# A change to a kernel

A Trainium2 kernel in raw Bass. Each change is traced through the code before it is run; then its result is given, and at the end why.

## The inputs

From the reference program:

~~~python
D_MODEL = 1024
BATCH = 1
SEQ = 256
DEPTH = 1
GRID_W = 64
CTX_LEN = 256
N_MIXERS = 2
N_HEADS = 16
HEAD_DIM = D_MODEL // N_HEADS
NA_MAX_ROWS = 8
NA_COLS = 16
POOL_SIZES = (2, 4, 8, 16)
N_POOL_GROUPS = len(POOL_SIZES)
POOL_GROUP_DIM = D_MODEL // N_POOL_GROUPS
N_EXPERTS = 32
TOP_K = 4
D_EXPERT = D_MODEL
SWIGLU_LIMIT = 7.0
SWIGLU_ALPHA = 1.702
RMS_EPS = 1e-6
N_ATTN_LAYERS = (DEPTH + N_MIXERS - 1) // N_MIXERS
N_POOL_LAYERS = DEPTH // N_MIXERS
kernel_name = 'hybrid_natten_pool_moe_dit'
_drawn_inputs = setup_inputs
def setup_inputs(seed: int = 0) -> dict:
    key = jax.random.key(seed)
    ks = jax.random.split(key, 20)
    f32 = jnp.float32
    D = D_MODEL
    nrm = lambda k, shape, s: jax.random.normal(k, shape, f32) * s
    return {
        'x': nrm(ks[0], (BATCH, SEQ, D), 1.0),
        'c': nrm(ks[1], (BATCH, D), 1.0),
        'ctx': nrm(ks[2], (BATCH, CTX_LEN, D), 1.0),
        'c_ctx': nrm(ks[3], (D,), 1.0),
        'ada_w': nrm(ks[4], (DEPTH, D, 6 * D), 0.5 * D ** -0.5),
        'ada_b': nrm(ks[5], (DEPTH, 6 * D), 0.02),
        'norm_g': 1.0 + nrm(ks[6], (DEPTH, 4, D), 0.05),
        'na_w_qkv': nrm(ks[7], (N_ATTN_LAYERS, D, 3 * D), D ** -0.5),
        'na_w_o': nrm(ks[8], (N_ATTN_LAYERS, D, D), D ** -0.5),
        'na_rpb': nrm(ks[9], (N_ATTN_LAYERS, N_HEADS, 2 * NA_MAX_ROWS - 1, 2 * NA_COLS - 1), 0.1),
        'pool_w': nrm(ks[10], (N_POOL_LAYERS, N_POOL_GROUPS, POOL_GROUP_DIM, POOL_GROUP_DIM), POOL_GROUP_DIM ** -0.5),
        'pool_b': nrm(ks[11], (N_POOL_LAYERS, N_POOL_GROUPS, POOL_GROUP_DIM), 0.02),
        'pool_scale': 1.0 + nrm(ks[12], (N_POOL_LAYERS, D), 0.1),
        'moe_w_router': nrm(ks[13], (DEPTH, D, N_EXPERTS), D ** -0.5),
        'moe_b_router': nrm(ks[14], (DEPTH, N_EXPERTS), 0.01),
        'moe_w_up': nrm(ks[15], (DEPTH, N_EXPERTS, D, 2 * D_EXPERT), D ** -0.5),
        'moe_b_up': nrm(ks[16], (DEPTH, N_EXPERTS, 2 * D_EXPERT), 0.02),
        'moe_w_down': nrm(ks[17], (DEPTH, N_EXPERTS, D_EXPERT, D), D_EXPERT ** -0.5),
        'moe_b_down': nrm(ks[18], (DEPTH, N_EXPERTS, D), 0.02),
    }
def setup_inputs(seed=0):
    import zlib
    import numpy as np
    out = dict(_drawn_inputs(seed))
    spreads = {}
    factors = {'na_rpb': 4.332, 'moe_b_up': 8.0, 'moe_b_down': 8.0, 'moe_b_router': 2.778}
    for name, (base, spread) in spreads.items():
        noise = np.random.default_rng([zlib.crc32(name.encode()), seed]).standard_normal(out[name].shape)
        drawn = base * np.exp(spread * noise) if base else spread * noise
        out[name] = __import__('jax').numpy.asarray(drawn.astype(out[name].dtype))
    for name, factor in factors.items():
        out[name] = (out[name] * factor).astype(out[name].dtype)
    return out
~~~

## The kernel

This version passes the check below. Parts that the changes do not touch are left out, as marked.

~~~python
from contextlib import ExitStack
import concourse.bass as bass
import numpy as np
from concourse import mybir
from concourse.alu_op_type import AluOpType as ALU
F32 = mybir.dt.float32
F32R = mybir.dt.float32r
BF16 = mybir.dt.bfloat16
I32 = mybir.dt.int32
ACT = mybir.ActivationFunctionType
AX = mybir.AxisListType
P = 128
D = 1024
TOK = 256
CTX = 256
KC = D // P
# ... lines 17 to 35 left out
HALF = 512
# ... lines 37 to 39 left out
ADA0_CHUNKS = ((0, 1), (2, 3), (5, 6), (8, 9))
# ... lines 41 to 46 left out
def build(nc, x, c, ctx_in, c_ctx, ada_w, ada_b, norm_g, w_qkv, w_o, rpb, w_router, b_router,
          w_up, b_up, w_down, b_down, out):
    with ExitStack() as st:
# ... lines 50 to 54 left out
        def sem(name):
            return st.enter_context(nc.semaphore(name))
        pair = [st.enter_context(nc.psum_tensor(f"pair{i}", [P, 2, HALF], F32)) for i in range(4)]
        bank = [pair[i // 2][:, i % 2, :] for i in range(8)]
# ... lines 59 to 61 left out
        tokens = sb("tokens", [P, 4, D])
        extra = sb("extra", [P, 3 * D])
# ... lines 64 to 77 left out
        v_round = also("v_round", [P, 4 * D])
        v_mem = sb("v_mem", [P, 4 * D])
# ... lines 80 to 97 left out
        late_high = also("late_high", [P, 4 * D])
        late = sb("late", [P, 4 * D])
        for i in range(4):
            mod_high.append(also("mod_high", [P, D]) if i == 3 else late_high[:, D * i:D * i + D])
            mod.append(sb("mod", [P, D]) if i == 3 else late[:, D * i:D * i + D])
# ... lines 103 to 106 left out
        gain_high, gain = late_high[:, 3 * D:4 * D], late[:, 3 * D:4 * D]
        adab = sb("adab", [P, 3, HALF])
        pT_high = also("pT_high", [P, 1024])
        pT_mem = sb("pT_mem", [P, 1024])
        probsT = hT_mem[:, 2048:4096].rearrange("p (u k t) -> p u k t", u=4, k=4)
        wtmp = pT_mem[:, 0:2 * GRID_W].rearrange("p (i c) -> p i c", i=2)
        grow = pT_mem[0:2 * KC, 640:768]
        crow, csig = pT_mem[0:2 * KC, 768:896], pT_mem[0:2 * KC, 896:1024]
        small = pT_mem[:, 0:12 * E].rearrange("p (i e) -> p i e", e=E)
        pick = pT_mem[:, 384:512].rearrange("p (t s) -> p t s", t=2)
        gT = pT_mem[0:E, 768:768 + TOK]
        comb = pT_mem[:, 512:768].rearrange("p (t a s) -> p t a s", t=2, a=2)
        w_high = [pT_high[:, :], gain_high]
        ident = sb("ident", [P, P])
        ones = sb("ones", [P, P])
        before = sb("before", [P, P])
        sel = sb("sel", [P, 2, P])
        pmod = sb("pmod", [P, 1])
        slot_no = sb("slot_no", [P, 2, SLOTS])
        qcol = sb("qcol", [P, 1])
        wmask = sb("wmask", [P, GRID_W])
        neghalf = sb("neghalf", [P, 1])
        condT = sb("condT", [P, KC, 32])
        gcol = sb("gcol", [P, 2 * KC])
        ada_rows = sb("ada_rows", [2 * KC, P])
        scol, hcol = sb("scol", [P, 4, 2, 2]), sb("hcol", [P, 4, 2, 2])
        ssq = sb("ssq", [P, 4])
        ssq2 = sb("ssq2", [P, 2, 2])
        ssq3 = sb("ssq3", [P, 2])
        ssq4 = sb("ssq4", [P, 2])
        ms = sb("ms", [P, 8, 2])
        rstd = sb("rstd", [P, 8, 2])
        nmax = sb("nmax", [P, 2, 2])
        psum_p = sb("psum_p", [P, 2, 2])
        rinv = sb("rinv", [P, 2, 2])
        wr = sb("wr", [P, KC, E])
        br = sb("br", [P, E])
        bup = ring[0:E, (ADA2 + 8) % RING, :]
        xe = hT_mem[:, 0:HALF]
        bup_parts = adab[:, 0:2, :].rearrange("p g n -> p (g n)").bitcast(BF16)[0:3 * E, :]
        bup_part = hT_mem[0:E, 2048:3072].bitcast(BF16)
        bdown = extra[0:E, 2048:3072]
        rank_e, gate_e2 = small[:, 6:8, :], small[:, 4:6, :]
        tables = hT_mem[:, 1024:2048]
        rT, count, first = tables[0:E, 0:TOK], tables[0:E, 259:260], tables[0:E, 260:261]
        classes = tables[0:E, 264:266]
        heavy, small_one, my_turn, twice, over, done = (tables[0:E, a:a + 1] for a in range(264, 270))
        middle_turn, heavy_lead, chosen_turn, upto, left, small_lead, at_half = (tables[0:E, a:a + 1] for a in range(272, 279))
        more = tables[0:E, 280:283]
        owner_fixed, owner_over, base_over, base_fixed = (tables[0:E, a:a + NCOL] for a in (704, 768, 832, 896))
        owner, base, place, inside = (tables[0:E, a:a + NCOL] for a in (320, 384, 448, 512))
        owner3 = tables[0:3 * E, 576:576 + NCOL]
        bsel = tables[0:3 * E, 640:640 + SLOTS // 2].bitcast(BF16)
        gate_slot = sb("gate_slot", [P, 1])
        zeros = sb("zeros", [1, P + HALF], BF16)
        rank_col = sb("rank_col", [P, 2, NCOL])
        gate_col = sb("gate_col", [P, 2, NCOL])
        block_no = sb("block_no", [E, NCOL])
        whose_i = sb("whose_i", [1, NCOL], I32)
        total_i = sb("total_i", [1, 1], I32)
        turn = sb("turn", [E, NCOL])
        turn_rank = sb("turn_rank", [E, NCOL])
        middle, last_one, number = sb("middle", [E, 1]), sb("last_one", [E, 1]), sb("number", [E, 1])
        slot_in = [sem(f"slot_in{i}") for i in range(RING)]
        expert_in = [sem(f"expert_in{j}") for j in range(PER)]
        last_in = sem("last_in")
        ring_free = sem("ring_free")
        split_step, x_split, ctx_high, ctx_split = sem("split_step"), sem("x_split"), sem("ctx_high"), sem("ctx_split")
        w_split, split_used = sem("w_split"), sem("split_used")
        in_g0, gcol_ready, cols_ready = sem("in_g0"), sem("gcol_ready"), sem("cols_ready")
        rowsT_done, mod_dve, mod_act = sem("rowsT_done"), sem("mod_dve"), sem("mod_act")
        in_c, in_adab, in_x, in_ctx = sem("in_c"), sem("in_adab"), sem("in_x"), sem("in_ctx")
        in_router, in_gain, in_res = sem("in_router"), sem("in_gain"), sem("in_res")
        in_bdown, in_bup, out_done = sem("in_bdown"), sem("in_bup"), sem("out_done")
        in_bias = [sem(f"in_bias{i}") for i in range(BIAS_SLOTS)]
        pool_step = sem("pool_step")
        consts = sem("consts")
        dve_step = sem("dve_step")
        adab_zero = sem("adab_zero")
        c_sig, c_silu, c_T, cond_ready = sem("c_sig"), sem("c_silu"), sem("c_T"), sem("cond_ready")
        rows_ready, bc_done = sem("rows_ready"), sem("bc_done")
        bc_dve, bc_act = sem("bc_dve"), sem("bc_act")
        ssq_ready, ms_ready, rstd_ready = sem("ssq_ready"), sem("ms_ready"), sem("rstd_ready")
        mod_ready, tr_done, tr_act = sem("mod_ready"), sem("tr_done"), sem("tr_act")
        proj_done, proj_act, proj_dve = sem("proj_done"), sem("proj_act"), sem("proj_dve")
        bias_ready, bias_used = sem("bias_ready"), sem("bias_used")
        s_done, max_ready, exp_ready = sem("s_done"), sem("max_ready"), sem("exp_ready")
        sum_inv, prob_ready, pT_done, pT_ready = sem("sum_inv"), sem("prob_ready"), sem("pT_done"), sem("pT_ready")
        o_done, o_ready = sem("o_done"), sem("o_ready")
        wo_done, x1_ready, h2_ready = sem("wo_done"), sem("x1_ready"), sem("h2_ready")
        in_rows, colsT_done, wr_ready, logit0_done, logit0_ready = sem("in_rows"), sem("colsT_done"), sem("wr_ready"), sem("logit0_done"), sem("logit0_ready")
        x1T_done, x1T_ready, logit_done = sem("x1T_done"), sem("x1T_ready"), sem("logit_done")
        part_logit_done, part_logit_ready = sem("part_logit_done"), sem("part_logit_ready")
        mx_used = sem("mx_used")
        exp_gate_in, exp_gate = sem("exp_gate_in"), sem("exp_gate")
        mask_ready, gates_ready, rank_done = sem("mask_ready"), sem("gates_ready"), sem("rank_done")
        gT_done, gT_ready = sem("gT_done"), sem("gT_ready")
        counts_done, blocks_ready, first_done = sem("counts_done"), sem("blocks_ready"), sem("first_done")
        owner_ready, rT_done, rT_ready, tables_done = sem("owner_ready"), sem("rT_done"), sem("rT_ready"), sem("tables_done")
        tables_ready, rank_ready, bsel_ready, bup_split = sem("tables_ready"), sem("rank_ready"), sem("bsel_ready"), sem("bup_split")
        xe_ready, xeT_done = sem("xe_ready"), sem("xeT_done")
        pick_ready, comb_ready = sem("pick_ready"), sem("comb_ready")
        gather_done, xT_ready, combT_done, combT_ready = sem("gather_done"), sem("xT_ready"), sem("combT_done"), sem("combT_ready")
        glu_done, glu_ready, lin_ready = sem("glu_done"), sem("glu_ready"), sem("lin_ready")
        sig_ready, pre_ready, act_ready = sem("sig_ready"), sem("pre_ready"), sem("act_ready")
        aT_low, aT_high, aT_dve, aT_act = sem("aT_low"), sem("aT_high"), sem("aT_dve"), sem("aT_act")
        y_ready, y_split, slot_gates = sem("y_ready"), sem("y_split"), sem("slot_gates")
        lin_done, y_done = sem("lin_done"), sem("y_done")
        heavy_ready, heavy_counted, over_ready = sem("heavy_ready"), sem("heavy_counted"), sem("over_ready")
        part_done, acc_done = sem("part_done"), sem("acc_done")
        gated, fin_ready = sem("gated"), sem("fin_ready")
        def chunk_here(eng, n):
            twice = any(n % RING in chunks for chunks in ADA0_CHUNKS)
            eng.wait_ge(slot_in[n % RING], 16 * (n // RING + 1 + twice))
        def expert_chunk_here(eng, p, j):
            eng.wait_ge(expert_in[j], p * 16 + 16)
        def slot_of(n):
            return (n + 8) % RING
        def tiles(b):
            rows = HALF_SLOTS if isinstance(b, int) and b < FIXED and PLACE_OF[b] in HALVES else SLOTS
            return P // rows, rows, D * rows // P
        def expert_chunk(p, j):
            i = (PER * p + j) % BUFS
            if i == 0:
                return kT_mem[:, :]
            if i == 1:
                return tokens[:, :, :].rearrange("p a d -> p (a d)")
            if i == 8:
                return late[:, :]
            return ring[:, 2 * i - 4:2 * i - 2, :].rearrange("p s n -> p (s n)")
        def proj_here(eng, i):
            if i % 8 == 7:
                eng.wait_ge(split_used, i + 1)
            else:
                eng.wait_ge(proj_done, KC // 2 + i - 8 + 1 - (i - 8) // 8)
        def q_bank(b):
            return bank[Q_BANK + b][:, :]
        def step_chunk(s):
            return (QQ[s // 2] if s < KC else KK + (s - KC) // 2)
        def step_columns(s):
            return slot_of(step_chunk(s)), slice(D * (s % 2), D * (s % 2) + D)
        def token_rows(src):
# ... lines 249 to 261 left out
        def wpair(n, i):
            return ring[:, slot_of(n + i // 2), D * (i % 2):D * (i % 2) + D]
# ... lines 264 to 283 left out
        def _(sp):
# ... lines 285 to 287 left out
            def source(n):
                if n in QQ:
                    return qkv_2k[QQ.index(n), :, :, 0:D]
                if n < ADA1:
                    what = 1 + (n - KK) // 4
                    return qkv_2k[(n - KK) % 4, :, :, D * what:D * what + D]
# ... lines 294 to 298 left out
            def load_modulation(x, i):
                n = ADA0_CHUNKS[x][i]
                rows = ada_w[0].rearrange("(i k p) n -> i p k n", p=P, k=4)[i]
                for kind in range(2):
                    c0 = D * kind + TOK * x
# ... lines 304 to 313 left out
            for x_ in range(3):
                load_modulation(x_, 0)
                load_modulation(x_, 1)
                load(QQ[x_])
# ... lines 318 to 365 left out
            with sp.Fori(FIXED, last_block) as b:
# ... lines 367 to 371 left out
                for half, landed in enumerate((expert_in[PER - 1], last_in)):
                    n = slice(2 * D * half, 2 * D * half + 2 * D)
# ... lines 374 to 382 left out
        def _(pool):
# ... lines 384 to 403 left out
                            pattern=[[1, P]], channel_multiplier=-1).then_inc(consts, 1)
            def powers(k, cols):
                pool.wait_ge(ms_ready, k + 1)
                g.tensor_tensor(rstd[:, k, 0:cols], ms[:, k, 0:cols], neghalf[:, 0:1].to_broadcast([P, cols]),
                                ALU.pow).then_inc(rstd_ready, 1)
            powers(0, 2)
            pool.wait_ge(consts, 9)
            pool.wait_ge(rstd_ready, 1)
            for j in range(2):
                pool.wait_ge(pool_step, 2 + j)
                g.iota(qcol[64 * j:64 * j + 64, :], [[0, 1]], base=GRID_W - 1, channel_multiplier=-1,
                       allow_small_or_imprecise_dtypes=True).then_inc(pool_step, 1)
            pool.wait_ge(pool_step, 4)
            g.iota(wmask[:, :], [[1, GRID_W]], base=0, channel_multiplier=0,
                   allow_small_or_imprecise_dtypes=True).then_inc(pool_step, 1)
            pool.wait_ge(pool_step, 5)
            g.tensor_scalar(qcol[:, :], qcol[:, :], -float(WIN // 2), 0.0, ALU.add, ALU.max).then_inc(pool_step, 1)
            pool.wait_ge(pool_step, 6)
            g.tensor_scalar(qcol[:, :], qcol[:, :], float(GRID_W - WIN), 0.0, ALU.min, ALU.add).then_inc(pool_step, 1)
            pool.wait_ge(pool_step, 7)
            g.tensor_scalar(wmask[:, :], wmask[:, :], qcol[:, 0:1], None, ALU.subtract).then_inc(pool_step, 1)
            pool.wait_ge(pool_step, 8)
            g.tensor_scalar(wtmp[:, 0, :], wmask[:, :], 0.0, NEG, ALU.is_lt, ALU.mult).then_inc(pool_step, 1)
            g.tensor_scalar(wtmp[:, 1, :], wmask[:, :], float(WIN - 1), NEG, ALU.is_gt, ALU.mult).then_inc(pool_step, 1)
            pool.wait_ge(pool_step, 10)
            g.tensor_tensor(wmask[:, :], wtmp[:, 0, :], wtmp[:, 1, :], ALU.add).then_inc(pool_step, 1)
            pool.wait_ge(pool_step, 11)
            powers(1, 2)
            pool.dma_start(wr[:, :, :], w_router[0].rearrange("(k p) e -> p k e", p=P)).then_inc(in_router, 16)
            pool.dma_start(br[:, :], b_router[0:1, :].to_broadcast([P, E])).then_inc(in_router, 16)
            for j in range(4):
                pool.wait_ge(ctx_high, j + 1)
                g.tensor_tensor(hT_low[:, 2 * j:2 * j + 2, TOK:2 * TOK], hT[:, 2 * j:2 * j + 2, TOK:2 * TOK],
                                h_high[j][:, :, TOK:2 * TOK], ALU.subtract).then_inc(ctx_split, 1)
            def gain_row(i):
                if i == 1:
                    pool.wait_ge(split_used, 24)
                else:
                    pool.wait_ge(bc_dve, 2 * i - 2)
                pool.dma_start(gain, norm_g[0][i:i + 1, :].to_broadcast([P, D])).then_inc(in_gain, 16)
            def mask_bias(h):
                s = h % BIAS_SLOTS
                pool.wait_ge(in_bias[s], 32 * (h // BIAS_SLOTS + 1))
                rows8 = bias[:, s, :].rearrange("p (i c) -> p i c", c=GRID_W)
                g.tensor_tensor(rows8, rows8, wmask[:, :].unsqueeze(1).to_broadcast([P, BIAS_ROWS, GRID_W]),
                                ALU.add).then_inc(bias_ready, 1)
            for h in range(BIAS_SLOTS):
                mask_bias(h)
            gain_row(1)
            for m in range(DUOS):
                pool.wait_ge(sum_inv, m + 1)
                for j in range(2):
                    pr = probs[2 * (m % 2) + j]
                    g.tensor_scalar(pr, pr, rinv[:, m % 2, j:j + 1], 1.0, ALU.mult, ALU.mult).then_inc(prob_ready, 1)
                if m in MASK_AT:
                    mask_bias(BIAS_SLOTS + MASK_AT.index(m))
                if m == BC_AT[3] + 1:
                    gain_row(2)
            gain_row(3)
            for k in range(2, 6):
                powers(k, 1)
            powers(6, 1)
            powers(7, 1)
        @block.scalar
        def _(sc):
            s = nc.scalar
            sc.dma_start(crow[0:KC, :], c.rearrange("a (k p) -> (a k) p", p=P)).then_inc(in_c, 16)
# ... lines 471 to 491 stand in the diff
            def take_tokens(i):
                sc.wait_ge(tr_done, i + 1)
                t, k0 = i // 2, 4 * (i % 2)
                s.activation(hT[:, k0:k0 + 4, P * t:P * t + P], bank[TR_BANK[i]][:, :].rearrange("p (k t) -> p k t", k=4),
                             ACT.Copy).then_inc(tr_act, 1)
            def modulate_odd(part, chunks):
                for k in chunks:
                    h = hT[:, k, TOK * part:TOK * part + TOK]
                    s.activation(h, h, ACT.Identity, bias=hcol[:, ada_row(k), ada_group(k), part:part + 1],
                                 scale=scol[:, ada_row(k), ada_group(k), part:part + 1]).then_inc(mod_act, 1)
            sc.wait_ge(in_x, 16)
            squares(0)
            squares(1)
            for i in range(4):
                take_tokens(i)
            sc.wait_ge(tr_act, 4)
            sc.wait_ge(cols_ready, 4)
            modulate_odd(0, (1,))
            sc.wait_ge(cols_ready, 8)
            modulate_odd(0, (3,))
            sc.wait_ge(in_ctx, 16)
            squares(2)
            squares(3)
            for x_ in range(2, 4):
                sc.wait_ge(cols_ready, 4 * x_ + 4)
                modulate_odd(0, (2 * x_ + 1,))
            for i in range(4, 8):
                take_tokens(i)
            sc.wait_ge(tr_act, 8)
            modulate_odd(1, range(1, KC, 2))
            for b in range(0, KC // 2, 2):
                sc.wait_ge(proj_done, b + 1)
                s.activation(two_rows(b), backwards(q_bank(b)), ACT.Copy, scale=HD ** -0.5).then_inc(proj_act, 1)
            for i in range(8, 24, 2):
                proj_here(sc, i)
                if i < 16:
                    s.activation(kT[:, i - 8, :], bank[i % 8][:, :], ACT.Copy).then_inc(proj_act, 1)
                else:
                    s.activation(v[:, (i - 16) // 2, 0:HALF], bank[i % 8][:, :], ACT.Copy).then_inc(proj_act, 1)
            def take_shift2(i):
                sc.wait_ge(bc_done, 2 + i + 1)
                s.activation(shift2[:, HALF * i:HALF * i + HALF], bank[7][:, :], ACT.Copy).then_inc(bc_act, 1)
            def softmax_exp(m):
                sc.wait_ge(max_ready, m + 1)
                if m >= 2:
                    sc.wait_ge(pT_done, m - 1)
                for j in range(2):
                    s.activation(probs[2 * (m % 2) + j], pair[m % 2][:, j, :], ACT.Exp, bias=nmax[:, m % 2, j:j + 1],
                                 accum_out=psum_p[:, m % 2, j:j + 1]).then_inc(exp_ready, 1)
            def take_probsT(m):
                sc.wait_ge(pT_done, m + 1)
                if m >= 2:
                    sc.wait_ge(o_done, m - 1)
                a = 2 * (m % 2)
                s.activation(probsT[:, a:a + 2, :, :].rearrange("p u k t -> p (u k t)"),
                             pair[2][:, :, :].rearrange("p u c -> p (u c)"), ACT.Copy).then_inc(pT_ready, 1)
            def turn_rows(g, first_row):
                sc.wait_ge(rows_ready, g + 4)
                for j in range(2):
                    row = first_row + 32 * j
                    k = KC * (g - 1) + 4 * j
                    sc.dma_start(ada_rows[k:k + 4, :], adab[row:row + 1, g, :].rearrange("a (m p) -> a m p", p=P)).then_inc(in_rows, 16)
            for m in range(DUOS):
                softmax_exp(m)
                if m == BC_AT[1]:
                    turn_rows(1, 64)
                if m == ADA2_AT + 3:
# ... lines 559 to 612 left out
            def block_step(b, is_first=False):
# ... lines 614 to 619 left out
                s.activation(sig, glu, ACT.Sigmoid, scale=ALPHA).then_inc(sig_ready, 1)
# ... lines 621 to 624 left out
                take_xT(b + 1)
                sc.wait_ge(y_done, b + 1)
                sc.wait_ge(slot_gates, b + 1)
                if not is_first:
                    sc.wait_ge(part_done, b * 4 + 4)
                s.activation(y_high, bank[2][:, :], ACT.Copy, scale=gate_slot[:, 0:1]).then_inc(y_ready, 1)
            block_step(0, is_first=True)
            last_block = number_of_blocks(sc)
            with sc.Fori(1, last_block) as b:
                block_step(b)
            for t in range(2):
                if t == 0:
                    sc.wait_ge(part_done, last_block * 4 + 2)
                else:
                    sc.wait_ge(acc_done, last_block * 4 + 2)
                sc.wait_ge(ssq_ready, 10 + t)
                s.activation(junk, carried_rows if t == 0 else acc[:, t, :], ACT.Square,
                             accum_out=ssq4[:, t:t + 1]).then_inc(ssq_ready, 1)
        @block.vector
        def _(ve):
            d = nc.vector
            steps = [0]
            def step(ins):
                ins.then_inc(dve_step, 1)
                steps[0] += 1
                ve.wait_ge(dve_step, steps[0])
            d.memset(adab[:, :, :], 0.0).then_inc(adab_zero, 1)
            d.memset(condT[:, :, :], 0.0).then_inc(cond_ready, 1)
            ve.wait_ge(c_sig, 1)
            d.tensor_tensor(csig, csig, crow, ALU.mult).then_inc(c_silu, 1)
            ve.wait_ge(pool_step, 2)
            ve.wait_ge(consts, 9)
            d.tensor_scalar(sel[:, 0, :], ones[:, :], 1.0, pmod[:, 0:1], ALU.subtract, ALU.is_equal)
            step(d.tensor_scalar(sel[:, 1, :], ones[:, :], pmod[:, 0:1], None, ALU.is_equal))
            def make_turns():
                d.memset(turn[:, FIXED + 1:NCOL], -1.0)
                d.memset(turn_rank[:, :], 0.0)
                middles = [p for p in range(2, E) if p not in TWICE and p not in HALVES]
                turns = {0: 0, 1: 1} | {p: 2 + i for i, p in enumerate(list(TWICE) + middles + list(HALVES))}
                b = 0
                while b <= FIXED:
                    end = b + 1
                    if PLACE_OF[b] in TWICE:
                        end = b + 2
                        d.memset(turn[:, b:end], float(turns[PLACE_OF[b]]))
                    else:
                        while end <= FIXED and turns[PLACE_OF[end]] - end == turns[PLACE_OF[b]] - b:
                            end += 1
                        d.tensor_scalar(turn[:, b:end], block_no[:, b:end], float(turns[PLACE_OF[b]] - b), None, ALU.add)
                    b = end
                d.tensor_scalar(number[:, :], pmod[0:E, :], 1.0, None, ALU.add)
                d.tensor_scalar(last_one[:, :], pmod[0:E, :], float(SECOND), None, ALU.is_equal)
                step(d.tensor_scalar(middle[:, :], pmod[0:E, :], float(SECOND), None, ALU.is_lt))
                for p in TWICE:
                    b = PLACE_OF.index(p) + 1
                    d.memset(turn_rank[:, b:b + 1], -float(SLOTS))
                step(d.scalar_tensor_tensor(middle[:, :], pmod[0:E, :], 0.0, middle[:, :], ALU.is_gt, ALU.mult))
            make_turns()
            def mean_squares(k, src, cols):
                d.tensor_scalar(ms[:, k, 0:cols], src, 1.0 / D, EPS, ALU.mult, ALU.add).then_inc(ms_ready, 1)
            def norm_tokens(part):
                ve.wait_ge(ssq_ready, 2 * part + 2)
                mean_squares(part, ssq[:, 2 * part:2 * part + 2], 2)
                ve.wait_ge(rstd_ready, part + 1)
                for t in range(2 * part, 2 * part + 2):
                    d.tensor_scalar(tokens[:, t, :], tokens[:, t, :], rstd[:, part, t % 2:t % 2 + 1], None,
                                    ALU.mult).then_inc(mod_ready, 1)
# ... lines 692 to 703 stand in the diff
                ve.wait_ge(rowsT_done, x_ + 1)
                cols = bank[2 + x_ % 2][:, n].rearrange("p (j s) -> p j s", j=4)
                gains = gcol[:, 2 * x_:2 * x_ + 2]
                for part in range(2):
                    d.scalar_tensor_tensor(scol[:, x_, :, part], cols[:, 2:4, part], 1.0, gains, ALU.add, ALU.mult).then_inc(cols_ready, 1)
                    d.tensor_copy(hcol[:, x_, :, part], cols[:, 0:2, part]).then_inc(cols_ready, 1)
                ve.wait_ge(cols_ready, 4 * x_ + 4)
            def modulate_even(part, chunks):
                for k in chunks:
                    h = hT[:, k, TOK * part:TOK * part + TOK]
                    d.tensor_scalar(h, h, scol[:, ada_row(k), ada_group(k), part:part + 1],
                                    hcol[:, ada_row(k), ada_group(k), part:part + 1], ALU.mult, ALU.add).then_inc(mod_dve, 1)
            def split_x(j):
                ve.wait_ge(mod_dve, j + 1)
                ve.wait_ge(mod_act, j + 1)
                h = hT[:, 2 * j:2 * j + 2, 0:TOK]
                step(d.tensor_copy(h_high[j][:, :, 0:TOK], h))
                d.tensor_tensor(hT_low[:, 2 * j:2 * j + 2, 0:TOK], h, h_high[j][:, :, 0:TOK], ALU.subtract).then_inc(x_split, 1)
            def high_ctx(j):
                ve.wait_ge(mod_dve, 4 + j + 1)
                ve.wait_ge(mod_act, 4 + j + 1)
                d.tensor_copy(h_high[j][:, :, TOK:2 * TOK], hT[:, 2 * j:2 * j + 2, TOK:2 * TOK]).then_inc(ctx_high, 1)
            def split_weights(s):
                if s % 2 == 0:
                    chunk_here(ve, step_chunk(s))
                if s >= 2:
                    ve.wait_ge(split_used, s - 1)
                slot, cols = step_columns(s)
                w = ring[:, slot, cols]
                step(d.tensor_copy(w_high[s % 2], w))
                d.tensor_tensor(ring_low[:, slot, cols], w, w_high[s % 2], ALU.subtract).then_inc(w_split, 1)
            def take_queries():
                for b in range(1, KC // 2, 2):
                    ve.wait_ge(proj_done, b + 1)
                    d.tensor_scalar(two_rows(b), backwards(q_bank(b)), HD ** -0.5, None, ALU.mult).then_inc(proj_dve, 1)
            def take_projections(what):
                for i in range(8 * what + 1, 8 * what + 8, 2):
                    proj_here(ve, i)
                    if what == 1:
                        d.tensor_copy(kT[:, i - 8, :], bank[i % 8][:, :]).then_inc(proj_dve, 1)
                    else:
                        d.tensor_copy(v[:, (i - 16) // 2, HALF:D], bank[i % 8][:, :]).then_inc(proj_dve, 1)
            def modulate_block(x_):
                modulate_even(0, (2 * x_,))
                split_x(x_)
            norm_tokens(0)
            take_columns(0)
            ve.wait_ge(pool_step, 11)
            split_weights(0)
            ve.wait_ge(tr_act, 4)
            modulate_block(0)
            split_weights(1)
            split_weights(2)
            take_columns(1)
            modulate_block(1)
            split_weights(3)
            split_weights(4)
            take_columns(2)
            modulate_block(2)
            split_weights(5)
            norm_tokens(1)
            split_weights(6)
            take_columns(3)
            modulate_block(3)
            split_weights(7)
            ve.wait_ge(tr_act, 8)
            modulate_even(1, range(0, KC, 2))
# ... lines 771 to 984 left out
                d.tensor_tensor(glu, glu, sig, ALU.mult).then_inc(pre_ready, 1)
                ve.wait_ge(lin_done, b + 1)
                d.tensor_scalar(lin, bank[1][:, :], LIMIT, -LIMIT, ALU.min, ALU.max).then_inc(lin_ready, 1)
                ve.wait_ge(pre_ready, b + 1)
                ve.wait_ge(lin_ready, b + 1)
                d.scalar_tensor_tensor(act, lin, 1.0, glu, ALU.add, ALU.mult).then_inc(act_ready, 1)
                ve.wait_ge(aT_low, b + 1)
                d.tensor_copy(aT[:, 0:2, :], bank[5][:, 0:TOK].rearrange("p (j s) -> p j s", j=2)).then_inc(aT_dve, 1)
                make_bsel(b + 1)
                make_comb(rank_col, gate_col, b + 1)
                ve.wait_ge(y_ready, b + 1)
                d.scalar_tensor_tensor(y_low, bank[2][:, :], gate_slot[:, 0:1], y_high, ALU.mult, ALU.subtract).then_inc(y_split, 1)
            block_step(0, is_first=True)
            block_step(1, is_second=True)
            last_block = number_of_blocks(ve)
            with ve.Fori(2, last_block) as b:
                block_step(b)
            ve.wait_ge(acc_done, last_block * 4)
            def gate_rows(t):
                if t == 0:
                    ve.wait_ge(part_done, last_block * 4 + 2)
                else:
                    ve.wait_ge(acc_done, last_block * 4 + 2)
                rows = carried_rows if t == 0 else acc[:, t, :]
                d.tensor_tensor(tmp[:, t, :], rows, gate2[:, :], ALU.mult).then_inc(gated, 1)
            def last_mean(t):
                ve.wait_ge(ssq_ready, 11 + t)
                mean_squares(6 + t, ssq4[:, t:t + 1], 1)
            def finish(t):
                ve.wait_ge(gated, t + 1)
                ve.wait_ge(rstd_ready, 7 + t)
                for i in range(2):
                    h = slice(HALF * i, HALF * i + HALF)
                    d.scalar_tensor_tensor(tmp[:, t, h], tmp[:, t, h], rstd[:, 6 + t, 0:1], x1[:, t, h],
                                           ALU.mult, ALU.add).then_inc(fin_ready, 1)
            add_part(1, last_block, banks=LAST_BANKS[1])
            last_mean(0)
            gate_rows(0)
            last_mean(1)
            finish(0)
            gate_rows(1)
            finish(1)
        @block.tensor
        def _(pe):
            mm, tr = nc.tensor.matmul, nc.tensor.transpose
            def idle_products(dst, count):
                for _ in range(count):
                    mm(dst[:, 0:P], ident[:, :], ident[:, :], start=True, stop=True)
            pe.wait_ge(consts, 9)
            idle_products(bank[3], 10)
            pe.wait_ge(c_silu, 1)
            pe.wait_ge(in_g0, 32)
            tr(bank[1][:, 2 * KC:4 * KC], grow, ident[0:2 * KC, 0:2 * KC])
            tr(bank[1][:, 0:2 * KC], csig, ident[0:2 * KC, 0:2 * KC]).then_inc(c_T, 1)
            pe.wait_ge(cond_ready, 2)
            def transpose_tokens(i):
                t, k0 = i // 2, 4 * (i % 2)
                pe.wait_ge(mod_ready, t + 1)
                if i >= 6:
                    pe.wait_ge(tr_act, i - 1)
                for j in range(4):
                    last = tr(bank[TR_BANK[i]][:, P * j:P * j + P], tokens[:, t, P * (k0 + j):P * (k0 + j) + P], ident[:, :])
                last.then_inc(tr_done, 1)
            def ada(g, b):
                for k in range(KC):
                    n = (ADA1, ADA2)[g - 1] + k
                    chunk_here(pe, n)
                    for j in range(4):
# ... lines 1053 to 1060 stand in the diff
                            c0 = D * (j // 2) + TOK * (k % 4) + P * (j % 2)
                            last = mm(bank[x_ % 2][32 * j:32 * j + 32, P * x_:P * x_ + P], condT[:, k, :],
                                      wchunk(n)[:, c0:c0 + P], start=k == 0, stop=k == KC - 1)
                    last.then_inc(ring_free, 1)
            def turn_columns(x_):
                pe.wait_ge(rows_ready, x_ + 1)
                n = slice(P * x_, P * x_ + P)
                tr(bank[2 + x_ % 2][:, n], adab[:, 0, n], ident[:, :]).then_inc(rowsT_done, 1)
            def broadcast(g, jobs, banks):
# ... lines 1070 to 1081 stand in the diff
                if s < KC:
                    pe.wait_ge(x_split, k // 2 + 1)
                elif s < 2 * KC:
                    pe.wait_ge(ctx_split, k // 2 + 1)
                slot, cols = step_columns(s)
                w_parts = ring_low[:, slot, cols], w_high[s % 2], w_high[s % 2]
                h_parts = h_high[k // 2][:, k % 2, :], h_high[k // 2][:, k % 2, :], hT_low[:, k, :]
                return list(enumerate(zip(w_parts, h_parts)))
            def query_step(k, tiles=range(KC)):
                parts = parts_of(k)
                if k == 0:
                    pe.wait_ge(tr_act, 4)
                    for b in range(KC // 2):
                        mm(q_bank(b), zeros[:, 0:P], zeros[:, P:P + HALF], start=True, stop=False)
                for i in tiles:
                    for part, (w, h) in parts:
                        last = mm(q_bank(i // 2)[:, TOK * (i % 2):TOK * (i % 2) + TOK], w[:, P * i:P * i + P], h[:, 0:TOK],
                                  start=False, stop=False)
                        if part == 0 and i == KC - 1 and k % 2 == 1:
                            last.then_inc(ring_free, 1)
                    if i == KC - 1:
                        last.then_inc(split_used, 1)
                    if k == KC - 1 and i % 2 == 1:
                        mm(q_bank(i // 2), zeros[:, 0:P], zeros[:, P:P + HALF], start=False, stop=True).then_inc(proj_done, 1)
            query_step(0)
            ada_block(1)
            query_step(1, (0, 1))
            turn_columns(1)
            query_step(1, range(2, KC))
            query_step(2)
            ada_block(2)
            query_step(3, (0, 1))
            turn_columns(2)
            query_step(3, range(2, KC))
            query_step(4)
            ada_block(3)
            query_step(5, (0, 1))
            turn_columns(3)
            query_step(5, range(2, KC))
            for i in range(4, 8):
                transpose_tokens(i)
            query_step(6)
            query_step(7)
            for s in range(KC, 3 * KC):
                what, k = s // KC, s % KC
                parts = parts_of(s)
                for i in range(8):
                    if k == 0 and what == 1 and i >= Q_BANK:
                        b = i - Q_BANK
                        pe.wait_ge(proj_act if b % 2 == 0 else proj_dve, b // 2 + 1)
                    elif k == 0 and what == 2:
                        pe.wait_ge(proj_act if i % 2 == 0 else proj_dve, 2 + i // 2 + 1)
                    for part, (w, h) in parts:
                        if what == 1:
                            out_, left, right = bank[i][:, :], w[:, P * i:P * i + P], h
                        else:
                            t, j = i // 2, i % 2
                            out_, left, right = bank[i][:, :], h[:, P * t:P * t + P], w[:, HALF * j:HALF * j + HALF]
                        last = mm(out_, left, right,
                                  start=k == 0 and part == 0, stop=k == KC - 1 and part == 2)
                        if part == 0 and i == 7 and k % 2 == 1:
                            last.then_inc(ring_free, 1)
                    if i == 7:
                        last.then_inc(split_used, 1)
                    elif k == KC - 1:
                        last.then_inc(proj_done, 1)
            def score(m):
                p, t = m // 2, m % 2
# ... lines 1150 to 1224 left out
            for t in range(2):
                if t == 1:
                    idle_products(bank[4], 2)
# ... lines 1228 to 1236 left out
                if t == 1:
                    idle_products(bank[4], 2)
# ... lines 1239 to 1251 left out
            idle_products(bank[4], 6)
            pe.wait_ge(mask_ready, 2)
            mm(bank[0][:, E:2 * E], before[:, :], mask[:, 1, :], start=False, stop=True).then_inc(rank_done, 1)
            idle_products(bank[4], 3)
# ... lines 1256 to 1327 left out
            def block_step(b, p, is_first=False, is_again=False, is_last=True):
# ... lines 1329 to 1332 left out
                def up_columns(w, half, n):
                    c0 = D * half + HALF * (n if parts == 2 else n // 2)
# ... lines 1335 to 1337 left out
                def up(half, k):
                    w = expert_chunk(p, k // 2)[:, 2 * D * (k % 2):2 * D * (k % 2) + 2 * D]
# ... lines 1340 to 1415 left out
                for k in range(KC):
# ... lines 1417 to 1421 left out
                    w = expert_chunk(p, UPS + half)[:, D * j:D * j + D]
# ... lines 1423 to 1448 left out
_INS = ["x", "c", "ctx", "c_ctx", "ada_w", "ada_b", "norm_g", "na_w_qkv", "na_w_o", "na_rpb", "moe_w_router",
        "moe_b_router", "moe_w_up", "moe_b_up", "moe_w_down", "moe_b_down"]
def kernel(**inputs):
# ... lines 1452 to 1459 left out
    args.append(nc.dram_tensor("out_x", (1, TOK, D), F32, kind="ExternalOutput").ap())
# ... lines 1461 to 1463 left out
~~~

## The check

Each version is built for the chip and then run in the instruction-level simulator with its race detector on. The run must end, and the outputs must be finite and agree with the reference within bounds. A version can fail by a data race, a semaphore race, a deadlock, NaN or inf, wrong values, a read of memory that it has not written, or a refusal by the build. The simulator fills memory that was never written with NaN and refuses most reads of bytes that still belong to an earlier tile.

## Change 1, to the kernel above

~~~diff
--- before.py
+++ after.py
@@ -471,21 +471,21 @@
             sc.dma_start(crow[KC:2 * KC, :], c_ctx.rearrange("(k p) -> k p", p=P)).then_inc(in_c, 16)
             sc.dma_start(grow[0:KC, :], norm_g[0][0:1, :].rearrange("a (k p) -> (a k) p", p=P)).then_inc(in_g0, 16)
             sc.dma_start(grow[KC:2 * KC, :], norm_g[0][2:3, :].rearrange("a (k p) -> (a k) p", p=P)).then_inc(in_g0, 16)
+            sc.wait_ge(in_c, 32)
+            s.activation(csig, crow, ACT.Sigmoid).then_inc(c_sig, 1)
             sc.wait_ge(adab_zero, 1)
             for r in range(2):
                 b0 = ada_b[0][0:2 * D].rearrange("(s x j n) -> s j x n", s=2, x=4, j=2)
                 for kind in range(2):
                     at = r + 64 * kind
                     sc.dma_start(adab[at:at + 33:32, 0, :].rearrange("j (x n) -> j x n", x=4), b0[kind]).then_inc(in_adab, 16)
-            for r in range(2):
-                sc.dma_start(adab[r:r + 97:32, 1:3, :], ada_b[0][2 * D:6 * D].rearrange("(g j n) -> j g n", g=2, j=4)).then_inc(in_adab, 16)
-            sc.wait_ge(in_c, 32)
-            s.activation(csig, crow, ACT.Sigmoid).then_inc(c_sig, 1)
             sc.wait_ge(c_T, 1)
             sc.wait_ge(cond_ready, 1)
             s.activation(gcol[:, :], bank[1][:, 2 * KC:4 * KC], ACT.Copy).then_inc(gcol_ready, 1)
             s.activation(condT[:, :, 0:2], bank[1][:, 0:2 * KC].rearrange("p (r k) -> p k r", r=2),
                          ACT.Copy).then_inc(cond_ready, 1)
+            for r in range(2):
+                sc.dma_start(adab[r:r + 97:32, 1:3, :], ada_b[0][2 * D:6 * D].rearrange("(g j n) -> j g n", g=2, j=4)).then_inc(in_adab, 16)
             def squares(t):
                 s.activation(kT_mem[:, D * t:D * t + D], tokens[:, t, :], ACT.Square,
                              accum_out=ssq[:, t:t + 1]).then_inc(ssq_ready, 1)
@@ -692,12 +692,13 @@
             def take_rows(g):
                 ve.wait_ge(ring_free, (ADA1, ADA2)[g - 1] + KC)
                 ve.wait_ge(rowsT_done if g == 1 else bc_done, 4)
+                ve.wait_ge(in_adab, 96)
                 rows = adab[:, g, :]
                 d.tensor_tensor(rows, bank[7][:, :], rows, ALU.add).then_inc(rows_ready, 1)
             def take_columns(x_):
                 n = slice(P * x_, P * x_ + P)
                 ve.wait_ge(ring_free, ADA0_FREED[x_])
-                ve.wait_ge(in_adab, 96)
+                ve.wait_ge(in_adab, 64)
                 d.tensor_tensor(adab[:, 0, n], bank[x_ % 2][:, n], adab[:, 0, n], ALU.add).then_inc(rows_ready, 1)
                 if x_ == 0:
                     ve.wait_ge(gcol_ready, 1)
@@ -1053,8 +1054,9 @@
                         last = mm(bank[b][32 * j:32 * j + 32, :], condT[:, k, :], wchunk(n)[:, HALF * j:HALF * j + HALF],
                                   start=k == 0, stop=k == KC - 1)
                     last.then_inc(ring_free, 1)
-            def ada_block(x_):
-                for i, n in enumerate(ADA0_CHUNKS[x_]):
+            def ada_block(x_, halves=range(2)):
+                for i in halves:
+                    n = ADA0_CHUNKS[x_][i]
                     chunk_here(pe, n)
                     for k in range(4 * i, 4 * i + 4):
                         for j in range(4):
@@ -1070,12 +1072,14 @@
                 for (r, j), b in zip(jobs, banks):
                     mm(bank[b][:, :], sel[32 * j:32 * j + 32, r, :], adab[32 * j:32 * j + 32, g, :],
                        start=True, stop=True).then_inc(bc_done, 1)
-            ada_block(0)
-            idle_products(bank[3], 6)
+            ada_block(0, (0,))
+            for i in range(2):
+                transpose_tokens(i)
+            ada_block(0, (1,))
+            for i in range(2, 4):
+                transpose_tokens(i)
             turn_columns(0)
-            for i in range(4):
-                transpose_tokens(i)
-            idle_products(bank[3], 8)
+            idle_products(bank[3], 10)
             def parts_of(s):
                 k = s % KC
                 pe.wait_ge(w_split, s + 1)
~~~

### Trace

1. Hunks in the diff's order.
   - Scalar prologue: `in_c` wait and `Sigmoid` into `csig` move above `wait_ge(adab_zero, 1)`. The two DMAs into `adab[r:r+97:32, 1:3, :]` (`in_adab`, 16 each) move below the `gcol` and `condT` activations.
   - Vector `take_rows`: new `wait_ge(in_adab, 96)`.
   - Vector `take_columns`: its `in_adab` wait falls from 96 to 64.
   - Tensor `ada_block(x_, halves=range(2))`: loops over given halves, touching `bank[x_ % 2]`, `slot_in` and `ring_free`.
   - Tensor start: `ada_block(0)` is split, with `transpose_tokens(0..1)` between the halves and `(2..3)` after. `turn_columns(0)` follows. Idle products on `bank[3]` go from 6 + 8 to 10.

2. Sigmoid move. `crow` is filled by two DMAs of 16 on `in_c`, both issued above, and `sc.wait_ge(in_c, 32)` still precedes the read. Does the vector engine need anything from scalar before `adab_zero`? `d.memset(adab...)` is its first instruction, and the `c_sig` wait comes after both memsets. The scalar wait on `adab_zero` therefore resolves, and every adab DMA still follows that wait. This closes.

3. Scalar to tensor cycle. Scalar waits `c_T` 1. PE raises it after `c_silu` 1 and `in_g0` 32. `c_silu` needs `c_sig`, now raised earlier, and both `in_g0` DMAs are issued before the waits. `cond_ready` goes 1 (memset), then 2 (scalar copy), and PE waits for 2 before any `ada_block`. No cycle.

4. Split modulation products. For `x_ = 0`, half 0 uses `ADA0_CHUNKS[0][0] = 0` with k = 0..3, and half 1 uses chunk 1 with k = 4..7. `start=k == 0` fires in half 0 and `stop=k == KC - 1` in half 1. Matmul order and `ring_free` increments are unchanged for PE. The other calls, `ada_block(1..3)`, use the default and get both halves.
   Does a token transpose in between clear the accumulation bits of `bank[0]`? The PSUM page of the Trainium skill says a `first_mm` write clears the whole 2 KiB bank on the quadrants written, so a transpose into bank 0 would spoil the sums. The value of `TR_BANK` is in left-out lines. The printed query step waits `tr_act` 4 before zeroing `Q_BANK + b`, which suggests those transposes sit in the query banks. No printed line puts them in bank 0, so no finding rests here.

5. Transpose waits. `transpose_tokens(0)` and `(1)` have t = 0 and wait `mod_ready` 1; `(2)` and `(3)` wait `mod_ready` 2. Vector raises these in `norm_tokens(0)`, which needs `ssq_ready` 2 and `rstd_ready` 1 and runs before `take_columns(0)`. Scalar raises `ssq_ready` in `squares(0)` and `squares(1)` after `in_x`, needing nothing from the modulation products. Pool's `powers(0, 2)` needs only `ms_ready` 1. PE can therefore stop between the halves without a cycle. Then `take_columns(0)` waits `ring_free >= ADA0_FREED[0]`, which half 1 supplies, and PE's `turn_columns(0)` waits `rows_ready` 1. Scalar's `take_tokens` needs only `tr_done`. This closes.

6. Idle products. They write `bank[3][:, 0:P]` after `turn_columns(0)`, which writes `bank[2]` columns 0..127. Vector reads `bank[2]` in `take_columns(0)`. Different banks, so no bank conflict. `turn_columns(1)` goes to `bank[3]` later on the same PE queue. Nothing found.

7. `take_rows`. It adds bank 7 into `adab[:, g, :]`, g = 1 or 2. Those bytes come from the two late DMAs. 96 is the total of the six DMAs (4 × 16 + 2 × 16), so 96 proves all have landed. Scalar reaches the late DMAs after step 3's waits, so the wait ends.

8. `take_columns` with 64. It reads `adab[:, 0, n]`, whose bias rows come from the first four DMAs: r = 0, 1 by kind = 0, 1, at rows 0/32, 64/96, 1/33 and 65/97. Their increments add to 64. The late pair writes `adab[..., 1:3, :]`, but on the same semaphore, for a possible 96.
   The question is whether 64 can be reached with one of the first four outstanding. That needs a late DMA to be in flight before the four have landed. Scalar's instructions between the groups are `wait_ge(c_T, 1)`, `wait_ge(cond_ready, 1)` and two activations. None waits on `in_adab`.

9. Could `c_T` imply that the first four have landed? `c_T` follows `c_silu` and `in_g0` 32. `c_silu` follows `c_sig`, raised by the Sigmoid, which is now issued before the four DMAs. `in_g0` covers the two `grow` DMAs, also issued before them. Neither depends on the four. The late pair can thus be issued while the first four are in flight.

10. Does the common Activation queue supply the order? The DMA page of the Trainium skill says completion is not FIFO per issuing engine. It also says that two DMAs in flight on one semaphore let a later one's early engine completions fill the count for an earlier one, and that only the completion semaphore orders them. Concrete case: three bias DMAs give 48 and one late DMA gives 16, which is 64 without the fourth bias DMA (rows 65 and 97).

11. Does anything order vector's wait before the late DMAs, or after all of them? `take_columns(0)` first waits `ring_free >= ADA0_FREED[0]`, a PE event gated by `cond_ready` 2. That shows scalar has passed the `condT` copy, and the next scalar instructions issue the late pair. So at the 64 wait those DMAs may be in flight or landed, and nothing holds them back. The earlier 96 was the full total and any completion order satisfied it. The 64 is a partial total of six increments that different sets can meet.

12. Consequence. `d.tensor_tensor(adab[:, 0, n], bank[x_ % 2][:, n], adab[:, 0, n], ALU.add)` may then overlap the fourth DMA's write, which is also an unordered access. The root is the wait itself, and a detector checking whether a wait can be met by different increments meets that first. In simulated time the four small early DMAs probably land long before the add, so the values may come out right.

13. Weighing. The removed idle products, the split accumulation and the moved Sigmoid show no printed fault; the `TR_BANK` values stay unseen. The certain structural fault is the `in_adab` 64 wait with six unordered 16-increments on one semaphore. The forecast is a semaphore race at that wait, with a data race on `adab[:, 0, :]` as the second reading.

Verdict before the run: it fails with a semaphore race (chance of passing: 10 in 100).

### Result

The version failed with a semaphore race.

~~~text
SemaphoreRace: DVE (I-2282) waits for semaphore $133 in_adab >= 64, which can be met by Activation (I-1940) (incremented it to 16), Activation (I-1941) (incremented it to 32), Activation (I-1942) (incremented it to 48), Activation (I-1943) (incremented it to 64) and also by Activation (I-1942) (incremented it to 48), Activation (I-1943) (incremented it to 64), Activation (I-1948) (incremented it to 80), Activation (I-1949) (incremented it to 96): on hardware the wait may pass after either.
~~~

## Trying a fix

Steps 8 to 11 found this fault: I-2282 is `take_columns` waiting for 64, I-1940 to I-1943 are the early bias DMAs, and I-1948 and I-1949 the late pair. The late increments must be ordered after the four early ones; the issuing scalar queue can supply that.

~~~diff
--- before.py
+++ after.py
@@ -485,4 +485,5 @@
             s.activation(condT[:, :, 0:2], bank[1][:, 0:2 * KC].rearrange("p (r k) -> p k r", r=2),
                          ACT.Copy).then_inc(cond_ready, 1)
+            sc.wait_ge(in_adab, 64)
             for r in range(2):
                 sc.dma_start(adab[r:r + 97:32, 1:3, :], ada_b[0][2 * D:6 * D].rearrange("(g j n) -> j g n", g=2, j=4)).then_inc(in_adab, 16)
~~~

Before the late pair is issued, only the four early DMAs can raise `in_adab`, so 64 proves that all four landed, and later increments follow those counted. `take_rows` keeps the full total of 96. The early DMAs need only `adab_zero`, so the scalar wait ends, and no semaphore is added. The main remaining risk is a hidden fault in the split products, should an unseen `TR_BANK` value touch `bank[0]`; that appears unlikely. Chance of passing: 88 in 100.

The patched version passed the check.

The pass confirms that the new wait removes the race (the patched version was not run on a chip). It cures the fault: the late pair cannot be issued until all four early DMAs have landed. The "must" before the patch was too strict: late increments ordered after vector's wait for 64 would have been safe too. The order comes from the added wait, not from the scalar queue alone. It gives up their overlap, and scalar's later instructions, `squares` included, now stand behind that wait. The forecast's remark on `TR_BANK` was a guess at left-out lines. The split products were not tested alone.

## Why change 1 failed

The rule that decides the case comes from the Trainium skill's DMA page: completion is not FIFO per issuing engine, and a later DMA's increments can fill the count meant for an earlier one. Before the change, `take_columns` waited for the full 96.

A chip could be harmed. By that page's formula, an HWDGE DMA on k engines (these are issued from Activation) adds 16 − k at once. With k = 2 for the four bias DMAs and k = 4 for the late pair, that is 56 + 24 = 80 before any data lands, so the add could read stale bias rows (not run).

The trace in hindsight. The forecast was right, and for the true cause. Steps 8 to 11 decided it, and they hold. Step 10's set, three bias DMAs and one late one, is one case; the message prints another, with both late ones. Step 4 rested on the left-out `TR_BANK` values and inferred the banks from the `tr_act` wait. The result does not print those values, but the patched version keeps the interleaved transposes and passed, so the check found no fault there. The data race that steps 12 and 13 put second has the same cause, and the wait before the late pair removes it.

To carry over. When some DMAs on a shared semaphore are issued later and a wait is lowered to the count of the early ones, check whether the late ones can be issued before that wait has passed and before the early ones have all landed. If they can, the lowered count does not prove that all the early DMAs have landed, even on one issuing queue.
